# Transformer block with several attentions and a mixture of experts, 256 tokens

A Trainium2 kernel in Tile, and a series of changes to it. Each change is traced through the code, then its result is given.

Projections run as `slab` calls: weights stream over the `nc.sync` queue into `wpool`, `split` makes high and low F32R halves in `whl`, and TensorE accumulates into two PSUM banks while `Pump` interleaves generators that evacuate earlier slabs and compute attention. Many large intermediate tiles share the tag `a4` of pool `big`, which has 21 slots. After the cross attention, router logits accumulate in `lp`, and eight groups of four experts gather up to 32 tokens per expert with one-hot matmuls, apply the gated feed-forward layers and scatter the results into `YS`. Experts with more than 32 tokens are handled by two `tc.For_i` loops inside `tc.If(full > SL)`. Tile derives all semaphores from the tile accesses and hands a slot on when every accessor of its earlier tile is done.

## The kernel

This version passes the check below. Parts that the changes do not touch are left out, as marked.

~~~python
import math
from collections import deque
from contextlib import ExitStack
from functools import partial
import ml_dtypes
import numpy as np
import concourse.bass as bass
import concourse.tile as tile
from concourse import mybir
from concourse._compat import with_exitstack
F32 = mybir.dt.float32
F32R = mybir.dt.float32r
BF = mybir.dt.bfloat16
I32 = mybir.dt.int32
AF = mybir.ActivationFunctionType
OP = mybir.AluOpType
AX = mybir.AxisListType
P = 128
D = 2048
T = 256
NEG = -1e30
EPS = 1e-6
SCALE = 128.0 ** -0.5
NE = 32
SL = 32
NG = NE // 4
TWO_PI_PARTS = 6
MANUAL = False
WARM = 9
WARM0 = 9
LATER = (9,)
def _pi_parts():
    r, parts = 2.0 * math.pi, []
    for _ in range(TWO_PI_PARTS - 1):
        e = math.floor(math.log2(r)) - 5
        c = math.floor(r / 2.0 ** e) * 2.0 ** e
        parts.append(c)
        r -= c
    parts.append(r)
    return parts
_CST = {}
def _constants():
# ... lines 43 to 62 left out
def _constants_bf():
    p = np.arange(P)[:, None]
    c = np.arange(P)[None, :]
    blk = np.arange(16)[None, :]
    parts = [p == c, np.where(c > p, NEG, 0.0), np.where(p >= c, NEG, 0.0), p < c, np.ones((P, P))]
    e, f = np.arange(8)[:, None], np.arange(8)[None, :]
    ahead = np.concatenate([f < e, f > e], 1).reshape(1, P)
    parts.append(np.broadcast_to(ahead, (P, P)))
    parts += [np.where((blk < 15) & (16 * blk + 31 <= p + i * P), 0.0, NEG) for i in range(2)]
    return np.ascontiguousarray(np.concatenate(parts, 1).astype(ml_dtypes.bfloat16))
_CST_ARRAY = _constants()
_CSTB_ARRAY = _constants_bf()
class Pump:
    def __init__(self, banks):
        self.queue, self.active, self.done = deque(), [], set()
        self.banks, self.width = banks, 2
    def add(self, gen, name=None):
        self.queue.append((gen, name))
    def now(self, gen, name=None):
        self.active.insert(0, (gen, name, True))
    def step(self):
        while self.queue and sum(not x[2] for x in self.active) < self.width:
            self.active.append((*self.queue.popleft(), False))
        for it in list(self.active):
            try:
                next(it[0])
            except StopIteration:
                self.active.remove(it)
                self.done.add(it[1])
    def until(self, *names):
        for _ in range(4000):
            if all(n in self.done for n in names):
                return
            self.step()
        raise RuntimeError(f"never done: {names}")
    def wait(self, *names):
        while not all(n in self.done for n in names):
            yield
    def take(self, n=1):
        while self.banks < n:
            yield
        self.banks -= n
    def give(self, n=1):
        self.banks += n
@with_exitstack
def tile_block(ctx: ExitStack, tc: tile.TileContext, A, out, stop=None, dbg=None):
    nc = tc.nc
    mm = nc.tensor.matmul
    V, S = nc.vector, nc.scalar
    manual = ctx.enter_context(ExitStack())
    if MANUAL:
        manual.enter_context(tc.manual_schedule())
    cst = ctx.enter_context(tc.tile_pool(name="cst", bufs=1))
    gap = ctx.enter_context(tc.tile_pool(name="gap", bufs=1))
    big = ctx.enter_context(tc.tile_pool(name="big", bufs=21))
    wpool = ctx.enter_context(tc.tile_pool(name="wpool", bufs=4))
    ps = ctx.enter_context(tc.tile_pool(name="ps", bufs=4, space=bass.MemoryType.PSUM))
    sm = ctx.enter_context(tc.tile_pool(name="sm", bufs=4))
    rt = ctx.enter_context(tc.tile_pool(name="rt", bufs=1))
    gap2 = ctx.enter_context(tc.tile_pool(name="gap2", bufs=1))
    gapr = ctx.enter_context(tc.tile_pool(name="gapr", bufs=1, side="right"))
    for pool, n in ((gap, 40), (gap2, 48), (gapr, 56)):
        pool.tile([P, n], F32, name="gap")
    att_stack, whl_stack = ExitStack(), ExitStack()
    att = att_stack.enter_context(tc.tile_pool(name="att", bufs=2))
    whl = whl_stack.enter_context(tc.tile_pool(name="whl", bufs=3, side="right"))
    pump = Pump(4)
    def a4(shape, dt, name):
        return big.tile(shape, dt, name=name, tag="a4")
    def wload(ap, pool=None):
        t = (pool or wpool).tile(list(ap.shape), F32, name="w", tag="w")
        nc.sync.dma_start(t, ap)
        return t
    def tap(name, ap):
        if dbg is not None and "d_" + name in dbg:
            nc.sync.dma_start(dbg["d_" + name], ap)
    def psum(tag, name="pt"):
        return ps.tile([P, 512], F32, name=name, tag=tag)
    def tok(i):
        return slice(i * P, (i + 1) * P)
    def split(hi, lo, src, scale=None):
        if scale is None:
            S.copy(hi, src)
            V.tensor_tensor(lo, src, hi.bitcast(F32), op=OP.subtract)
        else:
            S.activation(hi, src, AF.Copy, scale=scale)
            V.scalar_tensor_tensor(lo, src, scale, hi.bitcast(F32), op0=OP.mult, op1=OP.subtract)
    gains = cst.tile([P, 4, 16], F32, name="gains")
    ct = cst.tile([P, _CST_ARRAY.shape[1]], F32, name="ct")
    ctb = cst.tile([P, _CSTB_ARRAY.shape[1]], BF, name="ctb")
    pos_i = cst.tile([P, 2], I32, name="pos_i")
    gw = att.tile([P, 16, 24], F32, name="gw", tag="sba")
    peT = cst.tile([P, 2, 32], F32, name="peT")
    w2 = cst.tile([P, 2, P], F32, name="w2")
    wr = cst.tile([P, 16, 36], F32, name="wr")
    br = cst.tile([P, 36], F32, name="br")
    def load_small():
        nc.sync.dma_start(ct, A["cst"])
        nc.sync.dma_start(ctb, A["cstb"])
        nc.sync.dma_start(pos_i, A["pos"])
        nc.sync.dma_start(peT, A["peT"])
        nc.sync.dma_start(w2, A["w2"])
        nc.sync.dma_start(gw, A["w_g"])
        nc.sync.dma_start(wr, A["w_r"])
        nc.sync.dma_start(br, A["b_r"].to_broadcast([P, 36]))
    def C(n):
        o, w = _CST[n]
        return ct[:, o:o + w]
# ... lines 171 to 175 left out
    def split_next():
# ... lines 177 to 183 left out
        wh = whl.tile([P, 2, 512], F32R, name="wh")
        wl = whl.tile([P, 2, 512], F32R, name="wl")
        j = 4 * (c % 2) + 2 * hh
        split(wh, wl, raw[c // 2][:, j:j + 2])
        halves[n] = (wh, wl)
    def next_half():
        n = st["used"]
        st["used"] += 1
        while st["split"] <= n + 2 and st["split"] < 2 * nchunks:
            split_next()
        return halves.pop(n)
    count = [0]
    def k_steps(acc, q, L, last):
        for hh in range(2):
            wh, wl = next_half()
            hi, lo = L
            for jj in range(2):
                j = 2 * hh + jj
                for i in range(2):
                    mm(acc[i], hi[:, j, tok(i)], wh[:, jj], start=q + j == 0, stop=False)
                    mm(acc[i], hi[:, j, tok(i)], wl[:, jj], start=False, stop=False)
                    mm(acc[i], lo[:, j, tok(i)], wh[:, jj], start=False, stop=last and j == 3)
                pump.step()
    def evacuate(acc, finish, name):
        me = f"slab{count[0]}"
        count[0] += 1
        def run():
            yield from finish(acc)
            pump.done.add(me)
        pump.now(run(), name)
    def slab(nq, L, finish, name, pre=None):
        if count[0] >= 2:
            pump.until(f"slab{count[0] - 2}")
        acc = [psum("acc", "acc") for _ in range(2)]
        for q in range(nq):
            if pre:
                pre(q)
            k_steps(acc, q, L[q], q == nq - 1)
        evacuate(acc, finish, name)
    def rstd_of(ss, name, keep):
        v = sm.tile([P, 2], F32, name="rv")
        V.tensor_scalar(v, ss, 1.0 / D, EPS, op0=OP.mult, op1=OP.add)
        r = keep.tile([P, 2], F32, name=name)
        S.activation(r, v, AF.Sqrt)
        V.reciprocal(r, r)
        t = sm.tile([P, 2], F32, name="rt")
        V.tensor_tensor(t, r, r, op=OP.mult)
        V.tensor_tensor(t, t, v, op=OP.mult)
        V.tensor_scalar(t, t, -0.5, 1.5, op0=OP.mult, op1=OP.add)
        V.tensor_tensor(r, r, t, op=OP.mult)
        return r
    def row_stats(name, res, key):
        ss = sm.tile([P, 2, 2], F32, name="ss")
        rows = wload(A[key])
        yield
        for h in range(2):
            for i in range(2):
                junk = att.tile([P, 1024], BF, name="junk", tag="nat")
                S.activation(junk, rows[:, h, i], AF.Square, accum_out=ss[:, i, h:h + 1])
                yield
        s2 = sm.tile([P, 2], F32, name="s2")
# ... lines 245 to 247 left out
    R = {}
    identb, causb, strb, befb, oneb, aheadb = (ctb[:, x * P:x * P + P] for x in range(6))
    cmpb = ctb[:, 6 * P:].rearrange("p (i c) -> p i c", i=2)
    cosx = cst.tile([P, 2, 32], F32, name="cosx")
    sinx = cst.tile([P, 2, 32], F32, name="sinx")
    def tables():
        pos_f = sm.tile([P, 2], F32, name="pos_f", bufs=1)
        V.tensor_copy(pos_f, pos_i)
        ang = sm.tile([P, 2, 16], F32, name="ang", bufs=1)
# ... lines 257 to 259 left out
        nrot = sm.tile([P, 2, 16], F32, name="nrot", bufs=1)
# ... lines 261 to 272 left out
    def scales():
        yield from row_stats("rx", R, "x_nat")
        R["rxs"] = cst.tile([P, 2], F32, name="rxs")
        V.tensor_scalar(R["rxs"], R["rx"], SCALE, None, op0=OP.mult)
        R["nrx"] = cst.tile([P, 2], F32, name="nrx")
        V.tensor_scalar(R["nrx"], R["rx"], -1.0, None, op0=OP.mult)
    def natural(acc, scale, n=512):
        nat = att.tile([P, 512], F32, name="nat")
        S.activation(nat[:, :n], acc, AF.Copy, scale=scale)
        return nat
    def rope(nat, i, nh):
        x = nat[:, :nh * P].rearrange("p (h d) -> p h d", h=nh)
        t1 = att.tile([P, 4, 32], F32, name="rope1")
        t2 = att.tile([P, 4, 32], F32, name="rope2")
        cb = cosx[:, i, None, :].to_broadcast([P, nh, 32])
        V.tensor_tensor(t1[:, :nh], x[:, :, 0:32], cb, op=OP.mult)
        for a, b in ((0, 16), (16, 0)):
            sb = sinx[:, i, None, a:a + 16].to_broadcast([P, nh, 16])
            V.tensor_tensor(t2[:, :nh, a:a + 16], x[:, :, b:b + 16], sb, op=OP.mult)
        V.tensor_tensor(x[:, :, 0:32], t1[:, :nh], t2[:, :nh], op=OP.add)
    def to_T(nat, n, dst, i):
        yield from pump.take()
        tp = psum("att", "tp")
        for x in range(n):
            nc.tensor.transpose(tp[:, tok(x)], nat[:, tok(x)], ident)
        yield
        V.tensor_copy(dst[:, :, tok(i)], tp[:, :n * P].rearrange("p (h t) -> p h t", h=n))
        pump.give()
    kvcT = a4([P, 4, T], F32, "kvcT")
    def fin_kvc(acc):
        yield from pump.wait("scales", "tables")
        for i in range(2):
            nat = natural(acc[i], R["rx"][:, i:i + 1])
            yield
            rope(nat, i, 2)
            yield
            yield from to_T(nat, 4, kvcT, i)
    kcT = cst.tile([P, 2, 16], F32, name="kcT")
    vc = cst.tile([16, 2, P], F32, name="vc")
    def compress():
        hid = []
        for b in range(2):
            xb = a4([P, 32, 32], F32, "xb")
            nc.gpsimd.memset(xb, 0.0)
            yield from pump.wait("kvc")
            for kv in range(2):
                src = kvcT[:, 2 * b + kv].rearrange("p (c l) -> p l c", l=16)
# ... lines 320 to 325 left out
            for h in range(2):
                w = att.tile([P, 16, P], F32, name="PT1", tag="PT1", bufs=1)
# ... lines 328 to 333 left out
            hs = att.tile([P, P], F32, name="hs")
# ... lines 335 to 339 left out
            e = sm.tile([P, 32], F32, name="he")
# ... lines 341 to 343 left out
            hd = sm.tile([P, 32], F32, name="hd")
# ... lines 345 to 358 left out
    def fin_kv(c):
        def fin(acc):
            yield from pump.wait("scales", "tables")
            for i in range(2):
                nat = natural(acc[i][:, :256], R["rx"][:, i:i + 1], 256)
                S.activation(vsw[:, i, c * 256:c * 256 + 256], acc[i][:, 256:], AF.Copy, scale=R["rx"][:, i:i + 1])
                if c == 0:
                    pump.give()
                yield
                rope(nat, i, 2)
                yield
                yield from to_T(nat, 2, kswT[:, 2 * c:2 * c + 2], i)
        return fin
    def fin_T(dst, scale, roped):
        def fin(acc):
            for i in range(2):
                nat = natural(acc[i], R[scale][:, i:i + 1])
                yield
                if roped:
                    rope(nat, i, 4)
                    yield
                yield from to_T(nat, 4, dst, i)
        return fin
    def fin_nat(dst, scale):
        def fin(acc):
            for i in range(2):
                S.activation(dst[:, i], acc[i], AF.Copy, scale=R[scale][:, i:i + 1])
                yield
        return fin
    gn = cst.tile([P, 2, 24], F32, name="gn")
    def head_gates():
# ... lines 390 to 399 left out
        gc = att.tile([64, T], F32, name="gc", bufs=1)
# ... lines 401 to 410 left out
    OA = [(a4([P, 4, T], F32R, "oh"), a4([P, 4, T], F32R, "ol")) for _ in range(2)]
    QN = [None, None]
    unit = {}
    def cmp_part(kv, i):
        h0 = kv * 4
        yield from pump.wait("compress", "head_gates", f"q{kv}")
        yield from pump.take()
        cp = psum("att", "cp")
# ... lines 419 to 423 left out
        m = sm.tile([P, 4], F32, name="cm")
        V.tensor_reduce(out=m, in_=cv, axis=AX.X, op=OP.max, negate=True)
        pc = sm.tile([P, 4, 16], F32, name="pc")
# ... lines 427 to 430 left out
        den = sm.tile([P, 4], F32, name="cden")
# ... lines 432 to 442 left out
        pcT = att.tile([16, 512], F32, name="pcT", bufs=1)
# ... lines 444 to 446 left out
    def sel_head(kv, i, hh):
        n, nb, h = (i + 1) * P, 2 * (i + 1), kv * 4 + hh
        qT = QN[kv]
        yield from pump.wait(f"q{kv}", "kv0", "kv1", "head_gates")
        if hh == 0:
            yield from pump.wait(("pv", kv - 1, i) if kv else "compress")
            unit[kv, i, "PT"] = att.tile([P, nb, 4, P], F32, name=f"PT{i}", tag=f"PT{i}", bufs=1)
        PT = unit[kv, i, "PT"]
# ... lines 455 to 460 left out
        m = sm.tile([P, 2], F32, name="m")
        V.tensor_reduce(out=m, in_=sv, axis=AX.X, op=OP.max, negate=True)
        pn = att.tile([P, 2, T], F32, name="pn", bufs=3)
        den = sm.tile([P, 2], F32, name="den")
# ... lines 465 to 481 left out
    def pv_part(kv, i):
        nb = 2 * (i + 1)
        yield from pump.wait(("cmp", kv, i), *((kv, i, hh) for hh in range(4)))
        yield from pump.take()
        PT = unit[kv, i, "PT"]
# ... lines 487 to 495 left out
    def add_nsa(kv):
        for i in range(2):
            pump.add(cmp_part(kv, i), ("cmp", kv, i))
            for hh in range(4):
                pump.add(sel_head(kv, i, hh), (kv, i, hh))
            pump.add(pv_part(kv, i), ("pv", kv, i))
    OB = [None, None]
    KQV = [None, None]
    def sb_pair(g, pr):
        yield from pump.wait(f"sk{g}", f"sq{g}", f"sv{g}")
        if g or pr:
            yield from pump.wait(("sb", g, 0) if pr else ("sb", 0, 1))
        kT, qT, v = KQV[g]
        yield from pump.take(2)
        if pr == 0:
            OB[g] = (a4([P, 4, T], F32R, "oh"), a4([P, 4, T], F32R, "ol"))
        Z, AT = [], []
# ... lines 513 to 521 left out
        E = att.tile([P, 2, 384], F32, name="sbe", bufs=1)
# ... lines 523 to 536 left out
        for x in range(2):
            AT.append(att.tile([P, 384], F32, name="sba", tag="sba"))
# ... lines 539 to 552 left out
    XL = []
    def xT_split(t, q, gi, L):
        L.append((a4([P, 4, T], F32R, "xhi"), a4([P, 4, T], F32R, "xlo")))
        for j in range(4):
            k = 4 * q + j
            split(L[q][0][:, j], L[q][1][:, j], t[:, j], gains[:, gi, k:k + 1])
            yield
    nc.sync.dma_start(gains, A["gains"])
    warm = sm.tile([P, 2], F32, name="rv")
    nc.gpsimd.memset(warm, 0.0)
    S.activation(warm, warm, AF.Square)
    zt = a4([P, 512], BF, "zt")
    nc.gpsimd.memset(zt, 0.0)
    wp = psum("acc", "wp")
    for _ in range(WARM0):
        mm(wp, zt[:, :P], zt, start=True, stop=True)
    xt = [a4([P, 4, T], F32, "xt") for _ in every]
    raw[0] = wpool.tile([P, 8, 512], F32, name="w", tag="w")
    for a, b, c in ((0, 0, 2), (1, 0, 1), (1, 1, 2), (0, 2, 4), (1, 2, 4), (1, 4, 8)):
        nc.sync.dma_start((raw[0] if a else xt[0])[:, b:c], (A["dense"] if a else A["xT"])[0][:, b:c])
    for q in range(1, 4):
        nc.sync.dma_start(xt[q], A["xT"][q])
        raw[q] = wload(A["dense"][q])
    w0 = [(whl.tile([P, 2, 512], F32R, name="wh"), whl.tile([P, 2, 512], F32R, name="wl")) for _ in range(2)]
    for j, _ in enumerate(xT_split(xt[0], 0, 0, XL)):
        n, jj = divmod(j, 2)
        split(w0[n][0][:, jj], w0[n][1][:, jj], raw[0][:, j])
    halves[0], halves[1] = w0
    st["split"] = 2
    def x_rest():
        for q in range(1, 4):
            yield from xT_split(xt[q], q, 0, XL)
# ... lines 585 to 606 left out
    for g in range(2):
# ... lines 608 to 611 left out
        for pr in range(2):
            pump.add(sb_pair(g, pr), ("sb", g, pr))
    def fin_gate(dst):
        def fin(acc):
            for i in range(2):
                S.activation(dst[:, i], acc[i], AF.Sigmoid, scale=R["rx"][:, i:i + 1])
            yield
        return fin
    GA = []
# ... lines 621 to 624 left out
    def fin_ya(s):
        def fin(acc):
            for i in range(2):
                V.tensor_tensor(GA[s][:, i], GA[s][:, i], acc[i], op=OP.mult)
            yield
        return fin
# ... lines 631 to 633 left out
    ML = []
    def fin_yb(s, gb):
        def fin(acc):
            mh, ml = a4([P, 4, T], F32R, "mh"), a4([P, 4, T], F32R, "ml")
            ML.append((mh, ml))
            for i in range(2):
                V.tensor_tensor(gb[:, i], gb[:, i], acc[i], op=OP.mult)
                V.tensor_tensor(GA[s][:, i], GA[s][:, i], gb[:, i], op=OP.add)
                yield
                yield from pump.take()
                tp = psum("att", "tp")
                for h in range(4):
                    nc.tensor.transpose(tp[:, tok(h)], GA[s][:, i, tok(h)], ident)
                yield
                split(mh[:, :, tok(i)], ml[:, :, tok(i)], tp.rearrange("p (h t) -> p h t", h=4))
                pump.give()
                yield
        return fin
    for s in every:
        gb = a4([P, 2, 512], F32, "gb")
        slab(4, XL, fin_gate(gb), f"gb{s}")
        slab(2, OB, fin_yb(s, gb), f"yb{s}")
    X1, CL = [], []
    ss1 = cst.tile([P, 2, 4], F32, name="ss1")
    def squares(xr, ss, s, acc):
        for i in range(2):
            S.activation(acc[i], xr[:, i], AF.Square, accum_out=ss[:, i, s:s + 1])
    def turn(xr, pr):
        tp = psum("att", "tp").rearrange("p (a t) -> p a t", a=2)
        for a in range(2):
            for i in range(2):
                nc.tensor.transpose(tp[:, a, tok(i)], xr[:, i, tok(2 * pr + a)], ident)
        return tp
    def fin_o(s, xr):
        def fin(acc):
            for i in range(2):
                V.tensor_tensor(xr[:, i], xr[:, i], acc[i], op=OP.add)
            yield
            ch, cl = a4([P, 4, T], F32R, "ch"), a4([P, 4, T], F32R, "cl")
            for pr in range(2):
                yield from pump.take()
                tp = turn(xr, pr)
                yield
                for a in range(2):
                    j = 2 * pr + a
                    split(ch[:, j], cl[:, j], tp[:, a], gains[:, 1, 4 * s + j:4 * s + j + 1])
                pump.give()
            CL.append((ch, cl))
            squares(xr, ss1, s, acc)
# ... lines 683 to 691 left out
    def mem_T():
        mt = wload(A["memT"])
        for q in range(4):
            yield from xT_split(mt[:, q], q, 2, MX)
            pump.done.add(f"mx{q}")
        yield from row_stats("rm", R, "mem_nat")
    def x_scale():
        s2 = sm.tile([P, 2], F32, name="s2")
        V.tensor_reduce(out=s2, in_=ss1, axis=AX.X, op=OP.add)
        yield
        r1 = rstd_of(s2, "r1", cst)
        R["r1s"] = cst.tile([P, 2], F32, name="r1s")
        V.tensor_scalar(R["r1s"], r1, SCALE, None, op0=OP.mult)
    def fin_cq(acc):
        yield from x_scale()
        yield from fin_T(qcT, "r1s", False)(acc)
    def fin_ck(acc):
        yield from pump.wait("mem")
        yield from fin_T(kmT, "rm", False)(acc)
    pump.add(mem_T(), "mem")
    slab(4, CL, fin_cq, "cq", pre=lambda q: pump.until(f"o{q}"))
    slab(4, MX, fin_ck, "ck", pre=lambda q: pump.until(f"mx{q}"))
    OC = (a4([P, 4, T], F32R, "oh"), a4([P, 4, T], F32R, "ol"))
    early = {}
    def lent(ap):
        wt = [[a4([P, 2, 512], F32, "wa") for _ in range(2)] for _ in range(2)]
        for a in range(2):
            for h in range(2):
                nc.sync.dma_start(wt[a][h], ap[:, a, 2 * h:2 * h + 2])
        return lambda a, j: wt[a][j // 2][:, j % 2]
    early[6] = lent(A["w_gu"][0, 3])
    def cross(hh):
        yield from pump.wait("cq", "ck")
        yield from pump.take()
        sp = psum("att", "sp").rearrange("p (i s) -> p i s", i=2)
        for i in range(2):
            mm(sp[:, i], qcT[:, hh, tok(i)], kmT[:, hh], start=True, stop=True)
        yield
        m = sm.tile([P, 2], F32, name="m")
        V.tensor_reduce(out=m, in_=sp, axis=AX.X, op=OP.max, negate=True)
        pn = att.tile([P, 2, T], F32, name="pn", bufs=3)
        den = sm.tile([P, 2], F32, name="den")
# ... lines 734 to 747 left out
        if hh == 0:
            unit["x"] = att.tile([P, 4, 2, T], F32, name="PT1", tag="PT1", bufs=1)
        pT = unit["x"][:, hh]
        V.tensor_copy(pT, tp)
        pump.give()
        yield from pump.wait("cv")
        yield from pump.take()
        o = psum("att", "o")
# ... lines 756 to 765 left out
    ss2 = cst.tile([P, 2, 4], F32, name="ss2")
    whole, parts = [slice(0, 512)], [slice(0, 256), slice(256, 512)]
    s2 = sm.tile([P, 2], F32, name="s2")
    V.tensor_scalar(s2, OC[0][:, 3, 0:2].bitcast(F32), 0.0, None, op0=OP.is_gt)
    S.activation(s2, s2, AF.Sqrt)
    pump.banks -= 1
    lp = psum("att", "lp")
    X2 = X1
    NT = []
    def logits(s):
        for j in range(4):
            k = 4 * s + j
            for i in range(2):
                mm(lp[:, i * 36:i * 36 + 36], NT[s][:, j, tok(i)], wr[:, k], start=k + i == 0, stop=k == 15,
                   skip_group_check=True)
    def fin_co(s):
        xr = X2[s]
        def fin(acc):
            for c in parts if s == 3 else whole:
                for i in range(2):
                    V.tensor_tensor(xr[:, i, c], xr[:, i, c], acc[i][:, c], op=OP.add)
            if s == 3:
                squares(xr, ss2, s, acc)
            yield
            NT.append(a4([P, 4, T], F32, "nt"))
            yield from pump.take(2)
            TP = [turn(xr, pr) for pr in range(2)]
            if s == 3:
                logits(2)
            else:
                yield
            for pr in range(2):
                V.tensor_tensor(NT[s][:, 2 * pr:2 * pr + 2], TP[pr],
                                gains[:, 3, 4 * s + 2 * pr:4 * s + 2 * pr + 2, None].to_broadcast([P, 2, T]), op=OP.mult)
            pump.give(2)
            if s < 3:
                squares(xr, ss2, s, acc)
            if s != 2:
                yield
                logits(s)
        return fin
    att_stack.close()
    wleft = ctx.enter_context(tc.tile_pool(name="wleft", bufs=2))
    early[7] = lent(A["w_gu"][1, 3])
    for s in every:
        slab(1, [OC], fin_co(s), f"co{s}")
    pump.until(*(f"co{s}" for s in every))
    s2 = sm.tile([P, 2], F32, name="s2")
    V.tensor_reduce(out=s2, in_=ss2, axis=AX.X, op=OP.add)
    r2 = rstd_of(s2, "r2", cst)
    def r_(shape, name):
        return rt.tile(shape, F32, name=name)
    def bc(ap, axis, shape):
        return ap.unsqueeze(axis).to_broadcast(shape)
    lg = r_([P, 2, 36], "lg")
    for i in range(2):
        V.scalar_tensor_tensor(lg[:, i], lp[:, i * 36:i * 36 + 36], r2[:, i:i + 1], br, op0=OP.mult, op1=OP.add)
    wp = psum("acc", "wp")
    mm(wp[:36, :72], lg[:, 0], lg.rearrange("p i e -> p (i e)"), start=True, stop=True)
    for _ in range(WARM):
        mm(wp, identb, ctb[:, :512], start=True, stop=True)
    def first_max(src, n, name):
        m = r_([P, 2], name + "m")
        V.tensor_reduce(out=m, in_=src, axis=AX.X, op=OP.max)
        q = r_([P, 2, n], name + "q")
        V.tensor_tensor(q, src, bc(m, 2, [P, 2, n]), op=OP.is_equal)
        dsc = bc(C("desc")[:, :n], 1, [P, 2, n])
        V.tensor_tensor(q, q, dsc, op=OP.mult)
        f = r_([P, 2], name + "f")
        V.tensor_reduce(out=f, in_=q, axis=AX.X, op=OP.max)
        V.tensor_tensor(q, dsc, bc(f, 2, [P, 2, n]), op=OP.is_equal)
        return m, q
    gm, og = first_max(lg[:, :, 0:4], 4, "g")
    og4 = bc(og, 3, [P, 2, 4, 8])
    ein4 = r_([P, 2, 4, 8], "ein4")
    ein = r_([P, 2, 8], "ein")
    V.tensor_tensor(ein4, lg[:, :, 4:36].rearrange("p i (g e) -> p i g e", g=4), og4, op=OP.mult)
    V.tensor_reduce(out=ein, in_=ein4.rearrange("p i g e -> p i e g"), axis=AX.X, op=OP.add)
    cmp = a4([P, 2, 8, 16], F32, "gs")
    for h, op in enumerate((OP.is_ge, OP.is_gt)):
        V.tensor_tensor(cmp[:, :, :, 8 * h:8 * h + 8], bc(ein, 2, [P, 2, 8, 8]), bc(ein, 3, [P, 2, 8, 8]), op=op)
    V.tensor_tensor(cmp, cmp, bc(aheadb.rearrange("p (e f) -> p e f", e=8), 1, [P, 2, 8, 16]), op=OP.mult)
    place = r_([P, 2, 8], "place")
    V.tensor_reduce(out=place, in_=cmp, axis=AX.X, op=OP.add)
    sel = rt.tile([P, 2, 4, 8], BF, name="sel")
    for i in range(2):
        V.scalar_tensor_tensor(sel[:, i], bc(place[:, i], 1, [P, 4, 8]), 2.0, bc(og[:, i], 2, [P, 4, 8]),
                               op0=OP.is_lt, op1=OP.mult)
    sel = sel.rearrange("p i g e -> p i (g e)")
    rk = psum("acc", "rk")
    mm(rk[:, 0:32], befb, sel[:, 0], start=True, stop=True)
    mm(rk[:, 32:64], oneb, sel[:, 0], start=True, stop=False)
    mm(rk[:, 32:64], befb, sel[:, 1], start=False, stop=True)
    mm(wp[:, :64], identb, sel.rearrange("p i e -> p (i e)"), start=True, stop=True)
    for _ in range(2):
        mm(wp, identb, ctb[:, :512], start=True, stop=True)
    slot = r_([P, 2, 32], "slot")
    V.scalar_tensor_tensor(slot, rk[:, :64].rearrange("p (i e) -> p i e", i=2), 1.0, sel, op0=OP.add, op1=OP.mult)
    comb4 = r_([P, 2, 4, 8], "comb")
    comb = comb4.rearrange("p i g e -> p i (g e)")
    most_i = rt.tile([P, 1], I32, name="most_i")
    count_i = rt.tile([P, 32], I32, name="count_i")
    def combine():
        eg = r_([P, 2, 4], "eg")
        V.tensor_tensor(eg, lg[:, :, 0:4], bc(gm, 2, [P, 2, 4]), op=OP.subtract)
        S.activation(eg, eg, AF.Exp)
        pg = r_([P, 2], "pg")
        V.tensor_reduce(out=pg, in_=eg, axis=AX.X, op=OP.add)
        o1, o2, m1, w2e = r_([P, 2, 8], "o1"), r_([P, 2, 8], "o2"), r_([P, 2], "m1"), r_([P, 2], "w2e")
        V.tensor_scalar(o1, place, 0.0, None, op0=OP.is_equal)
        V.tensor_reduce(out=m1, in_=ein, axis=AX.X, op=OP.max)
        V.tensor_scalar(o2, place, 1.0, None, op0=OP.is_equal)
        V.tensor_tensor(ein, ein, o2, op=OP.mult)
        V.tensor_reduce(out=w2e, in_=ein, axis=AX.X, op=OP.add)
        V.tensor_tensor(w2e, w2e, m1, op=OP.subtract)
        S.activation(w2e, w2e, AF.Exp)
        w1e = r_([P, 2], "w1e")
        V.scalar_tensor_tensor(w1e, w2e, 1.0, pg, op0=OP.add, op1=OP.mult)
        V.reciprocal(w1e, w1e)
        V.tensor_tensor(w2e, w2e, w1e, op=OP.mult)
        V.tensor_tensor(o1, o1, bc(w1e, 2, [P, 2, 8]), op=OP.mult)
        V.tensor_tensor(o2, o2, bc(w2e, 2, [P, 2, 8]), op=OP.mult)
        V.tensor_tensor(o1, o1, o2, op=OP.add)
        V.tensor_tensor(comb4, bc(o1, 2, [P, 2, 4, 8]), og4, op=OP.mult)
        rk = psum("acc", "rk")
        for i in range(2):
            mm(rk[:, 64:96], oneb, sel[:, i], start=i == 0, stop=i == 1)
        V.tensor_copy(count_i, rk[:, 64:96])
        most = r_([P, 1], "most")
        V.tensor_reduce(out=most, in_=rk[:, 64:96], axis=AX.X, op=OP.max)
        V.tensor_copy(most_i, most)
    if stop == "front":
        combine()
        for s in every:
            nc.sync.dma_start(dbg["x2"][:, :, s], X2[s])
        nc.sync.dma_start(dbg["lg"], lg)
        nc.sync.dma_start(dbg["comb"], comb)
        nc.sync.dma_start(dbg["slot"], slot)
        whl_stack.close()
        return
    whl_stack.close()
    wright = ctx.enter_context(tc.tile_pool(name="wright", bufs=1, side="right"))
    mo = ctx.enter_context(tc.tile_pool(name="mo", bufs=2, side="right"))
    slots = [wpool] * 2 + [wleft] * 2 + [wpool] * 2 + [wright]
    loaded, taken = [0], [0]
    def wnext(ap):
        n = loaded[0]
        loaded[0] += 1
        if n in early:
            return early[n]
        if n in LATER:
            return lent(ap)
        p = slots[taken[0] % len(slots)]
        taken[0] += 1
        t = wload(ap, p)
        return lambda a, j: t[:, a, j]
    XT, YS = {}, []
    def gather_unit(g, u):
        if u == 0:
            XT[g] = ([], mo.tile([P, 2, 4, SL], F32, name="pg_", bufs=1))
            for i in range(2):
                for e in range(4):
                    V.tensor_scalar(XT[g][1][:, i, e], C("iota"), slot[:, i, 4 * g + e:4 * g + e + 1],
                                    r2[:, i:i + 1], op0=OP.is_equal, op1=OP.mult)
        L, pg_ = XT[g]
        if u % 2 == 0:
            L.append(a4([P, 8, P], F32, "xt"))
        gp = psum("att", "gx").rearrange("p (a t) -> p a t", a=4)
        for a in range(4):
            for i in range(2):
                mm(gp[:, a], X2[u][:, i, tok(a)], pg_[:, i].rearrange("p e s -> p (e s)"), start=i == 0, stop=i == 1)
        V.tensor_tensor(L[u // 2][:, 4 * (u % 2):4 * (u % 2) + 4], gp,
                        gains[:, 3, 4 * u:4 * u + 4, None].to_broadcast([P, 4, P]), op=OP.mult)
    def scatter(g, pT, ds, s, c):
        if len(YS) == s:
            YS.append(a4([P, 2, 512], F32, "y"))
        for i in range(2):
            yp = psum("att", "yp")[:, c]
            for x in range(2):
                mm(yp, pT[:, i], ds[:, x], start=x == 0, stop=x == 1)
            V.tensor_tensor(YS[s][:, i, c], (X2 if g == 0 else YS)[s][:, i, c], yp, op=OP.add)
        if g == NG - 1:
            measure(s, c)
    ss3 = rt.tile([P, 2, 5], F32, name="ss3")
    GF, YG = [], []
    def final_gains():
        rows = [a4([1, 1024], F32, "gs") for _ in range(2)]
        for h in range(2):
            nc.gpsimd.dma_start(rows[h], A["g_final"][:, h * 1024:(h + 1) * 1024])
        for h in range(2):
            GF.append(a4([P, 2, 512], F32, "gf"))
            for x in range(2):
                gp = psum("att", "gp")
                mm(gp, C("nones")[0:1], rows[h][:, x * 512:(x + 1) * 512], start=True, stop=True)
                S.activation(GF[h][:, x], gp, AF.Copy, scale=-1.0)
        YG.extend(a4([P, 2, 512], F32, "yg") for _ in every)
    def measure(s, c):
        col = 4 if c.start else s
        for i in range(2):
            junk = psum("att", "junk")
            S.activation(junk[:, c], YS[s][:, i, c], AF.Square, accum_out=ss3[:, i, col:col + 1])
        for i in range(2):
            nc.gpsimd.tensor_tensor(YG[s][:, i, c], YS[s][:, i, c], GF[s // 2][:, s % 2, c], op=OP.mult)
    def placing(g):
        pcm = mo.tile([P, 2, 4, SL], F32, name="pcm", bufs=1)
        for i in range(2):
            for e in range(4):
                z = 4 * g + e
                V.tensor_scalar(pcm[:, i, e], C("iota"), slot[:, i, z:z + 1], comb[:, i, z:z + 1],
                                op0=OP.is_equal, op1=OP.mult)
        tq = psum("att", "tq")
        for i in range(2):
            nc.tensor.transpose(tq[:, tok(i)], pcm[:, i].rearrange("p e s -> p (e s)"), ident)
        pT = mo.tile([P, 2, P], F32R, name="pT")
        V.tensor_scalar(pT.rearrange("p a b -> p (a b)"), tq[:, :T], 0.0, None, op0=OP.is_gt)
        cw = mo.tile([P, 1], F32, name="cw")
        V.tensor_reduce(out=cw, in_=tq[:, :T], axis=AX.X, op=OP.add)
        return pT, cw
    pend = deque()
    for g in range(NG):
# ... lines 986 to 988 left out
        H = []
        for y in range(2):
# ... lines 991 to 1003 left out
            if y == 0:
                gs2 = a4([P, 2, 512], F32, "gs")
            gs = gs2[:, y]
            S.copy(gs, gu)
            if y == 0:
                if g == 0:
                    combine()
                pT, cw = placing(g)
            tp = psum("att", "tp").rearrange("p (f e a s) -> p f e a s", f=4, e=2, a=2)
            for f in range(4):
                nc.tensor.transpose(tp[:, f].rearrange("p e a s -> p (e a s)"), gs[:, tok(f)], ident)
            h = mo.tile([P, 4, 2, SL], F32, name="h", bufs=3)
            S.activation(h, tp[:, :, :, 0], AF.Silu)
            V.tensor_tensor(h, h, tp[:, :, :, 1], op=OP.mult)
            H.append(h)
        if last:
            V.tensor_scalar(ss3[:, 0, 0:1], H[1][:, 0, 0, 0:1], 0.0, None, op0=OP.is_gt)
            S.activation(ss3[:, 1, 0:1], ss3[:, 0, 0:1], AF.Sqrt)
        for s, c in ((s, c) for s in every for c in (parts if last and s == 3 else whole)):
            if last and s == 3:
                wl4 = wnext(A["w_dl"][c.start // 256])
                wd = [partial(wl4, e) for e in range(4)]
# ... lines 1026 to 1039 left out
    scatter(*pend.popleft())
    manual.close()
    full = nc.values_load(most_i[0:1, 0:1], min_val=0, max_val=T)
    with tc.If(full > SL):
        over = mo.tile([P, 2, 32], F32, name="over")
        V.tensor_scalar(over, slot, float(SL), None, op0=OP.is_gt)
        V.tensor_tensor(over, over, comb, op=OP.mult)
        dg = mo.tile([P, 2, P], F32, name="pT")
        tmp = mo.tile([P, 2], F32, name="tmp", bufs=1)
        for i in range(2):
            V.tensor_scalar(dg[:, i], ident, r2[:, i:i + 1], None, op0=OP.mult)
        XA = []
        for q in range(4):
            xt = a4([P, 4, T], F32, "xt")
            for j in range(4):
                gp = psum("att", "gx")
                for i in range(2):
                    mm(gp[:, tok(i)], X2[q][:, i, tok(j)], dg[:, i], start=True, stop=True)
                S.activation(xt[:, j], gp[:, :T], AF.Copy, scale=gains[:, 3, 4 * q + j:4 * q + j + 1])
            XA.append(xt)
        pairs = count_i.rearrange("p (z x) -> p z x", x=2)
        over2 = over.rearrange("p i (z x) -> p i z x", x=2)
        gu2 = A["w_gu"].rearrange("(z x) q p k j c -> z x q p (k j) c", x=2)
        dn2 = A["w_dn"].rearrange("z s p x f c -> z x s p f c")
        for x in range(2):
            with tc.For_i(0, NE // 2, 1) as z:
                here = nc.values_load(pairs[0:1, bass.ds(z, 1), x], min_val=0, max_val=T)
                with tc.If(here > SL):
                    co = mo.tile([P, 2], F32, name="co")
                    for i in range(2):
                        V.tensor_copy(co[:, i:i + 1], over2[:, i, bass.ds(z, 1), x])
                    gu = [psum("acc", "gu") for _ in range(4)]
                    for q in range(4):
                        w = wpool.tile([P, 8, 512], F32, name="w", tag="w")
# ... lines 1074 to 1079 left out
                    GS, HT = a4([P, 2, 512], F32, "gs"), a4([P, 2, 512], F32, "ds")
# ... lines 1081 to 1088 left out
                    for s in every:
                        w = wpool.tile([P, 4, 512], F32, name="w", tag="w")
# ... lines 1091 to 1100 left out
    s2 = sm.tile([P, 2], F32, name="s2")
# ... lines 1102 to 1107 left out
_IN_ORDER = [1024, 1536, 0, 512, 2048, 3608, 2584, 4632, 4120, 3096, 5144] + [5656 + 512 * s for s in range(8)]
def layout(inputs):
    f = {k: np.asarray(v) for k, v in inputs.items()}
    cc = np.ascontiguousarray
    def slabs(w, cols):
        k = w.shape[0] // 512
        return np.stack([cc(w[:, c:c + 512].reshape(k, 4, P, 512).transpose(0, 2, 1, 3)) for c in cols])
    def halves(x):
        return cc(x.reshape(2, P, 2, 1024).transpose(1, 2, 0, 3))
    def tr(x):
        return cc(x.T.reshape(4, 4, P, T).transpose(0, 2, 1, 3))
# ... lines 1119 to 1133 left out
    A = {
# ... lines 1135 to 1153 left out
def kernel(**inputs):
    import concourse.bacc as _bacc
    from concourse.bass_utils import run_bass_kernel_spmd as _run
    arrays = layout(inputs)
    nc = _bacc.Bacc("TRN2", target_bir_lowering=False, num_devices=1, dynamic_dma_scratch_size=2048)
    A = {n: nc.dram_tensor("in_" + n, a.shape, mybir.dt.from_np(a.dtype), kind="ExternalInput").ap()
         for n, a in arrays.items()}
    out = nc.dram_tensor("out", (2, P, D), F32, kind="ExternalOutput").ap()
    with tile.TileContext(nc) as tc:
        tile_block(tc, A, out)
    r = _run(nc, [{"in_" + n: a for n, a in arrays.items()}], core_ids=[0])
    return r.results[0]["out"].reshape(1, T, D)
~~~

## The check

Each version is built for the chip and then run in the instruction-level simulator with its race detector on. The run must end, and the outputs must be finite and agree with the reference within bounds. A version can fail by a data race (a PSUM bank conflict among them), a semaphore race, a deadlock, NaN or inf, wrong values, a read of memory that it has not written, or a refusal by the build. The simulator fills memory that was never written with NaN and refuses most reads of bytes that still belong to an earlier tile. Tile gives a tile its slot at its first write; tiles of one tag take their slots in the order in which the code first writes them, while other ready work may be reordered; a deadlock over slots is found when the kernel is built.

## Change 1, to the kernel above

~~~diff
--- before.py
+++ after.py
@@ -26,9 +26,8 @@
 NG = NE // 4
 TWO_PI_PARTS = 6
 MANUAL = False
-WARM = 9
+WARM = 7
 WARM0 = 9
-LATER = (9,)
 def _pi_parts():
     r, parts = 2.0 * math.pi, []
     for _ in range(TWO_PI_PARTS - 1):
@@ -121,7 +120,7 @@
     rt = ctx.enter_context(tc.tile_pool(name="rt", bufs=1))
     gap2 = ctx.enter_context(tc.tile_pool(name="gap2", bufs=1))
     gapr = ctx.enter_context(tc.tile_pool(name="gapr", bufs=1, side="right"))
-    for pool, n in ((gap, 40), (gap2, 48), (gapr, 56)):
+    for pool, n in ((gap, 40), (gap2, 80), (gapr, 56)):
         pool.tile([P, n], F32, name="gap")
     att_stack, whl_stack = ExitStack(), ExitStack()
     att = att_stack.enter_context(tc.tile_pool(name="att", bufs=2))
@@ -810,6 +809,7 @@
     for s in every:
         slab(1, [OC], fin_co(s), f"co{s}")
     pump.until(*(f"co{s}" for s in every))
+    early[9] = lent(A["w_gu"][3, 0])
     s2 = sm.tile([P, 2], F32, name="s2")
     V.tensor_reduce(out=s2, in_=ss2, axis=AX.X, op=OP.add)
     r2 = rstd_of(s2, "r2", cst)
@@ -913,8 +913,6 @@
         loaded[0] += 1
         if n in early:
             return early[n]
-        if n in LATER:
-            return lent(ap)
         p = slots[taken[0] % len(slots)]
         taken[0] += 1
         t = wload(ap, p)
~~~

The change issues the load of `A["w_gu"][3, 0]` as `early[9]` right after the `co` slabs instead of inside `wnext`, drops `LATER`, lowers `WARM` to 7 and widens the `gap2` tile to 80. Two things are to be checked: whether the four `wa` tiles find `a4` slots whose release depends on no later write, and whether the `wnext` call numbered 9 asks for exactly `A["w_gu"][3, 0]`.

`X2` (four tiles), `early[6]` and `early[7]` (four `wa` each) hold twelve of the 21 `a4` slots until the expert groups run, which leaves nine. Of these `OC` takes two and `NT` four. `OC` is last read by the matmuls of the `co` slabs and `NT[s]` by `logits(s)`, all issued before `pump.until(*(f"co{s}" for s in every))` returns. The four new tiles wait on earlier work only. With them 16 slots are held, and the other five take `cmp`, the first group's two `xt` and `gs2`.

The printed keys fix the numbering. `early[6]` is `A["w_gu"][0, 3]` and `early[7]` is `A["w_gu"][1, 3]`, so one pass over `y` takes eight loads, two experts per quarter: n = 8y + 2q + x. Call 9 is y = 1, q = 0, x = 1, hence expert 3, quarter 0.

`wnext` raises `loaded` before it looks in `early`, and a lent load never touched `taken`, so the rotation over `slots` stays. The same `lent` builds the same views, and call 9 receives its weights.

Verdict: it passes the check.

Result: the version passed the check.

## Change 2, to the kernel above

~~~diff
--- before.py
+++ after.py
@@ -1061,8 +1061,8 @@
         over2 = over.rearrange("p i (z x) -> p i z x", x=2)
         gu2 = A["w_gu"].rearrange("(z x) q p k j c -> z x q p (k j) c", x=2)
         dn2 = A["w_dn"].rearrange("z s p x f c -> z x s p f c")
-        for x in range(2):
-            with tc.For_i(0, NE // 2, 1) as z:
+        with tc.For_i(0, NE // 2, 1) as z:
+            for x in range(2):
                 here = nc.values_load(pairs[0:1, bass.ds(z, 1), x], min_val=0, max_val=T)
                 with tc.If(here > SL):
                     co = mo.tile([P, 2], F32, name="co")
~~~

The change swaps the two overflow loops, so that one `tc.For_i` over `z` holds the bodies for both values of `x`. Two things are to be checked: whether `pairs`, `over2`, `gu2` and `dn2` still name the same expert for every `z` and `x`, and whether the second body's `co`, `gu`, `w`, `GS` and `HT` obtain slots that the first body has released.

`pairs[0:1, bass.ds(z, 1), x]` is column 2z + x of `count_i`. `over2` splits the columns of `over` alike, `gu2` maps `(z x)` to index 2z + x, and `dn2` takes pair z, member x. The swap visits each of the 16 × 2 combinations once, so every view still names expert 2z + x.

`co` has two slots in `mo`, and the `gu` and `w` tiles of one body already fill the four slots of their tags in either order. `GS` and `HT` use `a4`, with 21 slots. `X2`, `YS`, `YG` and `XA` hold four each and `GF` two, 18 in all. `X2` is read inside the enclosing `tc.If`, `XA` feeds the loop, and overflow changes `YS`, so `YG` must be formed again from `YS` and `GF`. Three slots are free.

The loop is one control-flow block and starts only when as many slots are free as its body uses: two `GS` and two `HT`, four. A hand-over between the bodies would come after that start. The loop waits for a fourth slot, whose holder is released only beyond the loop, and the build deadlocks at a `gs` tile.

Verdict: it deadlocks.

Result: the version deadlocked.

~~~text
DeadlockException: Deadlock detected!
Tile gs_9276 (needed by I-9170, BassTileLoopBlock from kernel.py::1064) is waiting for a slot of tag 'a4' of pool 'big' (bufs=21); only 18 of that tag's slots are held (by gf_8293, gf_8300, x1_4356, x1_4512, x1_4672, x1_4832, xt_9102, xt_9119, xt_9136, xt_9153, y_6312, y_6356, y_6399, y_6429, yg_8307, yg_8308, yg_8309, yg_8310), but this control-flow block can't start until as many are free as its body uses.
If the tiles on a line above must be live at the same time, raise bufs= for their tag or give some of them another tag.
  line 1162, in kernel: with tile.TileContext(nc) as tc:
~~~

## Change 3, on top of change 1

~~~diff
--- before.py
+++ after.py
@@ -560,12 +560,13 @@
     warm = sm.tile([P, 2], F32, name="rv")
     nc.gpsimd.memset(warm, 0.0)
     S.activation(warm, warm, AF.Square)
+    xw = wpool.tile([P, 16, T], F32, name="w", tag="w")
+    xt = [xw[:, 4 * q:4 * q + 4] for q in every]
     zt = a4([P, 512], BF, "zt")
     nc.gpsimd.memset(zt, 0.0)
     wp = psum("acc", "wp")
     for _ in range(WARM0):
         mm(wp, zt[:, :P], zt, start=True, stop=True)
-    xt = [a4([P, 4, T], F32, "xt") for _ in every]
     raw[0] = wpool.tile([P, 8, 512], F32, name="w", tag="w")
     for a, b, c in ((0, 0, 2), (1, 0, 1), (1, 1, 2), (0, 2, 4), (1, 2, 4), (1, 4, 8)):
         nc.sync.dma_start((raw[0] if a else xt[0])[:, b:c], (A["dense"] if a else A["xT"])[0][:, b:c])
@@ -712,8 +713,9 @@
     slab(4, MX, fin_ck, "ck", pre=lambda q: pump.until(f"mx{q}"))
     OC = (a4([P, 4, T], F32R, "oh"), a4([P, 4, T], F32R, "ol"))
     early = {}
-    def lent(ap):
-        wt = [[a4([P, 2, 512], F32, "wa") for _ in range(2)] for _ in range(2)]
+    def lent(ap, pool=None):
+        wt = [[(pool if pool and a and h else big).tile([P, 2, 512], F32, name="wa", tag="a4") for h in range(2)]
+              for a in range(2)]
         for a in range(2):
             for h in range(2):
                 nc.sync.dma_start(wt[a][h], ap[:, a, 2 * h:2 * h + 2])
@@ -810,6 +812,11 @@
         slab(1, [OC], fin_co(s), f"co{s}")
     pump.until(*(f"co{s}" for s in every))
     early[9] = lent(A["w_gu"][3, 0])
+    whl_stack.close()
+    wright = ctx.enter_context(tc.tile_pool(name="wright", bufs=1, side="right"))
+    more = ctx.enter_context(tc.tile_pool(name="more", bufs=1, side="right"))
+    early[10] = lent(A["w_gu"][2, 1], more)
+    mo = ctx.enter_context(tc.tile_pool(name="mo", bufs=1))
     s2 = sm.tile([P, 2], F32, name="s2")
     V.tensor_reduce(out=s2, in_=ss2, axis=AX.X, op=OP.add)
     r2 = rstd_of(s2, "r2", cst)
@@ -835,6 +842,8 @@
         V.tensor_reduce(out=f, in_=q, axis=AX.X, op=OP.max)
         V.tensor_tensor(q, dsc, bc(f, 2, [P, 2, n]), op=OP.is_equal)
         return m, q
+    one = rt.tile([P, 64], F32, name="one", tag="one")
+    nc.gpsimd.memset(one, 1.0)
     gm, og = first_max(lg[:, :, 0:4], 4, "g")
     og4 = bc(og, 3, [P, 2, 4, 8])
     ein4 = r_([P, 2, 4, 8], "ein4")
@@ -860,18 +869,21 @@
     for _ in range(2):
         mm(wp, identb, ctb[:, :512], start=True, stop=True)
     slot = r_([P, 2, 32], "slot")
-    V.scalar_tensor_tensor(slot, rk[:, :64].rearrange("p (i e) -> p i e", i=2), 1.0, sel, op0=OP.add, op1=OP.mult)
+    V.scalar_tensor_tensor(slot, rk[:, :64].rearrange("p (i e) -> p i e", i=2), one[:, 0:1], sel, op0=OP.add, op1=OP.mult)
     comb4 = r_([P, 2, 4, 8], "comb")
     comb = comb4.rearrange("p i g e -> p i (g e)")
     most_i = rt.tile([P, 1], I32, name="most_i")
     count_i = rt.tile([P, 32], I32, name="count_i")
     def combine():
-        eg = r_([P, 2, 4], "eg")
+        room = rt.tile([P, 64], F32, name="room", tag="one")
+        def cut(a, n):
+            return room[:, a:a + 2 * n].rearrange("p (i e) -> p i e", i=2)
+        eg = cut(0, 4)
         V.tensor_tensor(eg, lg[:, :, 0:4], bc(gm, 2, [P, 2, 4]), op=OP.subtract)
         S.activation(eg, eg, AF.Exp)
-        pg = r_([P, 2], "pg")
+        pg = room[:, 8:10]
         V.tensor_reduce(out=pg, in_=eg, axis=AX.X, op=OP.add)
-        o1, o2, m1, w2e = r_([P, 2, 8], "o1"), r_([P, 2, 8], "o2"), r_([P, 2], "m1"), r_([P, 2], "w2e")
+        o1, o2, m1, w2e = cut(16, 8), cut(32, 8), room[:, 10:12], room[:, 12:14]
         V.tensor_scalar(o1, place, 0.0, None, op0=OP.is_equal)
         V.tensor_reduce(out=m1, in_=ein, axis=AX.X, op=OP.max)
         V.tensor_scalar(o2, place, 1.0, None, op0=OP.is_equal)
@@ -879,7 +891,7 @@
         V.tensor_reduce(out=w2e, in_=ein, axis=AX.X, op=OP.add)
         V.tensor_tensor(w2e, w2e, m1, op=OP.subtract)
         S.activation(w2e, w2e, AF.Exp)
-        w1e = r_([P, 2], "w1e")
+        w1e = room[:, 14:16]
         V.scalar_tensor_tensor(w1e, w2e, 1.0, pg, op0=OP.add, op1=OP.mult)
         V.reciprocal(w1e, w1e)
         V.tensor_tensor(w2e, w2e, w1e, op=OP.mult)
@@ -901,11 +913,7 @@
         nc.sync.dma_start(dbg["lg"], lg)
         nc.sync.dma_start(dbg["comb"], comb)
         nc.sync.dma_start(dbg["slot"], slot)
-        whl_stack.close()
         return
-    whl_stack.close()
-    wright = ctx.enter_context(tc.tile_pool(name="wright", bufs=1, side="right"))
-    mo = ctx.enter_context(tc.tile_pool(name="mo", bufs=2, side="right"))
     slots = [wpool] * 2 + [wleft] * 2 + [wpool] * 2 + [wright]
     loaded, taken = [0], [0]
     def wnext(ap):
@@ -918,13 +926,15 @@
         t = wload(ap, p)
         return lambda a, j: t[:, a, j]
     XT, YS = {}, []
+    def hot(dst, g, weight):
+        shape = [P, 2, 4, SL]
+        V.tensor_tensor(dst, bc(bc(C("iota"), 1, [P, 4, SL]), 1, shape), bc(slot[:, :, 4 * g:4 * g + 4], 3, shape),
+                        op=OP.is_equal)
+        V.tensor_tensor(dst, dst, weight, op=OP.mult)
     def gather_unit(g, u):
         if u == 0:
             XT[g] = ([], mo.tile([P, 2, 4, SL], F32, name="pg_", bufs=1))
-            for i in range(2):
-                for e in range(4):
-                    V.tensor_scalar(XT[g][1][:, i, e], C("iota"), slot[:, i, 4 * g + e:4 * g + e + 1],
-                                    r2[:, i:i + 1], op0=OP.is_equal, op1=OP.mult)
+            hot(XT[g][1], g, bc(bc(r2, 2, [P, 2, 4]), 3, [P, 2, 4, SL]))
         L, pg_ = XT[g]
         if u % 2 == 0:
             L.append(a4([P, 8, P], F32, "xt"))
@@ -965,12 +975,8 @@
         for i in range(2):
             nc.gpsimd.tensor_tensor(YG[s][:, i, c], YS[s][:, i, c], GF[s // 2][:, s % 2, c], op=OP.mult)
     def placing(g):
-        pcm = mo.tile([P, 2, 4, SL], F32, name="pcm", bufs=1)
-        for i in range(2):
-            for e in range(4):
-                z = 4 * g + e
-                V.tensor_scalar(pcm[:, i, e], C("iota"), slot[:, i, z:z + 1], comb[:, i, z:z + 1],
-                                op0=OP.is_equal, op1=OP.mult)
+        pcm = mo.tile([P, 2, 4, SL], F32, name="pcm", tag="pcm")
+        hot(pcm, g, bc(comb[:, :, 4 * g:4 * g + 4], 3, [P, 2, 4, SL]))
         tq = psum("att", "tq")
         for i in range(2):
             nc.tensor.transpose(tq[:, tok(i)], pcm[:, i].rearrange("p e s -> p (e s)"), ident)
@@ -1010,7 +1016,7 @@
             tp = psum("att", "tp").rearrange("p (f e a s) -> p f e a s", f=4, e=2, a=2)
             for f in range(4):
                 nc.tensor.transpose(tp[:, f].rearrange("p e a s -> p (e a s)"), gs[:, tok(f)], ident)
-            h = mo.tile([P, 4, 2, SL], F32, name="h", bufs=3)
+            h = mo.tile([P, 4, 2, SL], F32, name="h", bufs=2)
             S.activation(h, tp[:, :, :, 0], AF.Silu)
             V.tensor_tensor(h, h, tp[:, :, :, 1], op=OP.mult)
             H.append(h)
~~~

The change moves `xt` into a `wpool` tile, opens `wright` and a single-buffered `mo` earlier beside a new pool `more`, preloads `early[10]`, builds one-hots with `hot`, and shares a slot between `one` and `room`. Two things are to be checked: whether `raw[3]` gets a `w` slot without depending on work behind it, and whether each `pT` is last read by `scatter` before the next `placing` writes its slot.

The `w` tag of `wpool` has four slots, first written by `xw`, `raw[0]`, `raw[1]` and `raw[2]`, so `raw[3]` needs one back. `nc.sync.dma_start(xt[q], A["xT"][q])` precedes `raw[q] = wload(A["dense"][q])` even at q = 3, so `xw` is fully loaded ahead of it. The `xT_split` readers of `xw` need only `xw`, `gains`, loaded first, and eight `a4` tiles beside `zt`. None of them needs `raw[3]`, so `xw` is released and the load proceeds.

`mo` now has one slot for `pT`. The next `pT` gets it when every `mm(yp, pT[:, i], ds[:, x], ...)` of the earlier group is done. A `scatter` still in `pend` reads its own group's `pT` and `ds` and a residual tile, nothing from the next `pT`. `tq` meanwhile holds one of four `att` banks, so `yp` finds a bank, and the last `scatter` precedes `dg`.

`one` is last read in forming `slot`, before `room` is written in `combine`. The preloads put 12 + 3 `wa` and four `X2` tiles in `a4`, 19 of 21; `cmp` gives its slot back once `place` is formed, and `early[6]` and `early[7]` free eight after the first products, which need only two `xt`.

Verdict: it passes the check.

Result: the version passed the check.

## Change 4, on top of change 1

~~~diff
--- before.py
+++ after.py
@@ -26,7 +26,7 @@
 NG = NE // 4
 TWO_PI_PARTS = 6
 MANUAL = False
-WARM = 7
+WARM = 9
 WARM0 = 9
 def _pi_parts():
     r, parts = 2.0 * math.pi, []
@@ -120,7 +120,7 @@
     rt = ctx.enter_context(tc.tile_pool(name="rt", bufs=1))
     gap2 = ctx.enter_context(tc.tile_pool(name="gap2", bufs=1))
     gapr = ctx.enter_context(tc.tile_pool(name="gapr", bufs=1, side="right"))
-    for pool, n in ((gap, 40), (gap2, 80), (gapr, 56)):
+    for pool, n in ((gap, 40), (gap2, 72), (gapr, 56)):
         pool.tile([P, n], F32, name="gap")
     att_stack, whl_stack = ExitStack(), ExitStack()
     att = att_stack.enter_context(tc.tile_pool(name="att", bufs=2))
@@ -918,13 +918,15 @@
         t = wload(ap, p)
         return lambda a, j: t[:, a, j]
     XT, YS = {}, []
+    def hot(dst, g, weight):
+        shape = [P, 2, 4, SL]
+        V.tensor_tensor(dst, bc(bc(C("iota"), 1, [P, 4, SL]), 1, shape), bc(slot[:, :, 4 * g:4 * g + 4], 3, shape),
+                        op=OP.is_equal)
+        V.tensor_tensor(dst, dst, weight, op=OP.mult)
     def gather_unit(g, u):
         if u == 0:
             XT[g] = ([], mo.tile([P, 2, 4, SL], F32, name="pg_", bufs=1))
-            for i in range(2):
-                for e in range(4):
-                    V.tensor_scalar(XT[g][1][:, i, e], C("iota"), slot[:, i, 4 * g + e:4 * g + e + 1],
-                                    r2[:, i:i + 1], op0=OP.is_equal, op1=OP.mult)
+            hot(XT[g][1], g, bc(bc(r2, 2, [P, 2, 4]), 3, [P, 2, 4, SL]))
         L, pg_ = XT[g]
         if u % 2 == 0:
             L.append(a4([P, 8, P], F32, "xt"))
~~~

The change builds `pg_` with two broadcast `V.tensor_tensor` calls in a new `hot` instead of eight `V.tensor_scalar` calls, and sets `WARM` to 9 and the `gap2` tile to 72. Two things are to be checked: whether the nested `bc` views pair each `pg_` element with its own `iota`, `slot` and `r2` values, and whether both writes of `pg_` complete before the matmuls in `gather_unit` read it.

`bc` is `ap.unsqueeze(axis).to_broadcast(shape)`. `C("iota")` is [P, 32]; two insertions at axis 1 give [P, 2, 4, 32] and keep s as the moving index. `slot[:, :, 4 * g:4 * g + 4]` is [P, 2, 4] and repeats along axis 3, and `r2` is [P, 2] and repeats along e and s. Element (i, e, s) is therefore (`iota`[s] equals `slot`[i, 4g + e]) times `r2`[i], the pair of operations that each `V.tensor_scalar` applied.

The first `V.tensor_tensor` writes all 256 columns of `pg_`, the second reads and rewrites them, and the matmuls come after `hot` in `gather_unit`. The Trainium skill's page on VectorE modes says the DRAIN does not make a same-engine read after write safe and that a semaphore does; Tile derives one from the accesses to `dst`, and the matmuls wait for the second write alike. Both inputs start at partition 0, so the page's hang condition on different quadrants does not arise.

`pg_` has `bufs=1`, so the next group's `hot` waits for this group's 32 matmuls. `WARM` counts warm matmuls into `wp`, and `gap2` shrinks by 32 bytes a partition.

Verdict: it passes the check.

Result: the version passed the check.

## Change 5, on top of change 1

~~~diff
--- before.py
+++ after.py
@@ -26,7 +26,7 @@
 NG = NE // 4
 TWO_PI_PARTS = 6
 MANUAL = False
-WARM = 7
+WARM = 9
 WARM0 = 9
 def _pi_parts():
     r, parts = 2.0 * math.pi, []
@@ -120,7 +120,7 @@
     rt = ctx.enter_context(tc.tile_pool(name="rt", bufs=1))
     gap2 = ctx.enter_context(tc.tile_pool(name="gap2", bufs=1))
     gapr = ctx.enter_context(tc.tile_pool(name="gapr", bufs=1, side="right"))
-    for pool, n in ((gap, 40), (gap2, 80), (gapr, 56)):
+    for pool, n in ((gap, 40), (gap2, 72), (gapr, 56)):
         pool.tile([P, n], F32, name="gap")
     att_stack, whl_stack = ExitStack(), ExitStack()
     att = att_stack.enter_context(tc.tile_pool(name="att", bufs=2))
@@ -789,20 +789,34 @@
             NT.append(a4([P, 4, T], F32, "nt"))
             yield from pump.take(2)
             TP = [turn(xr, pr) for pr in range(2)]
-            if s == 3:
-                logits(2)
-            else:
-                yield
+            yield
             for pr in range(2):
                 V.tensor_tensor(NT[s][:, 2 * pr:2 * pr + 2], TP[pr],
                                 gains[:, 3, 4 * s + 2 * pr:4 * s + 2 * pr + 2, None].to_broadcast([P, 2, T]), op=OP.mult)
             pump.give(2)
-            if s < 3:
-                squares(xr, ss2, s, acc)
-            if s != 2:
-                yield
-                logits(s)
+            squares(xr, ss2, s, acc)
+            yield
+            logits(s)
         return fin
+    def fin_last(acc):
+        xr = X2[3]
+        yield from pump.wait("co2")
+        NT.append(a4([P, 4, T], F32, "nt"))
+        yield from pump.take(2)
+        TP = [psum("att", "tp").rearrange("p (a t) -> p a t", a=2) for _ in range(2)]
+        for i in range(2):
+            for c in parts if i else whole:
+                V.tensor_tensor(xr[:, i, c], xr[:, i, c], acc[i][:, c], op=OP.add)
+            squares(xr, ss2, 3, acc, [i])
+            for pr in range(2):
+                for a in range(2):
+                    nc.tensor.transpose(TP[pr][:, a, tok(i)], xr[:, i, tok(2 * pr + a)], ident)
+            for pr in range(2):
+                V.tensor_tensor(NT[3][:, 2 * pr:2 * pr + 2, tok(i)], TP[pr][:, :, tok(i)],
+                                gains[:, 3, 12 + 2 * pr:14 + 2 * pr, None].to_broadcast([P, 2, P]), op=OP.mult)
+            logits(3, [i])
+        pump.give(2)
+        yield
     att_stack.close()
     wleft = ctx.enter_context(tc.tile_pool(name="wleft", bufs=2))
     early[7] = lent(A["w_gu"][1, 3])
~~~

The change gives `fin_co` one common tail of `squares`, `yield` and `logits` for every `s`, defines `fin_last`, and sets `WARM` to 9 and the `gap2` tile to 72. Two things are to be checked: whether every executed call of `squares` and `logits` matches its definition's parameters, and whether column 3 of `ss2` holds one sum of squares per row after all `squares` calls for `s == 3`.

`squares(xr, ss, s, acc)` and `logits(s)` take four parameters and one. `fin_co` calls `squares(xr, ss2, s, acc)` and `logits(s)`, which match. The calls with an extra `[i]` stand only in the body of `fin_last`, and the slab loop passes `fin_co(s)` for all four `s`, so that body never runs. `logits` now runs once for each `s`, 16 values of `k` in all. The single `start=True`, at `k + i == 0`, belongs to `logits(0)`, which `fin_co(0)` reaches at its fourth resumption; the four `pump.step()` calls of the next slab provide these.

For `s == 3` the retained `if s == 3:` branch calls `squares`, and the common tail calls it again. Both read the same finished `xr`, since only the transposes read it in between. `accum_out` stores its sum: `row_stats` aims it at a fresh `ss`, and `measure`, in column 0, at `ss3` values that a comparison and its square root had set to 0 or 1. The second store leaves the same sum in column 3 of `ss2`. Both writes to `acc[i]` follow the additions that read it.

Verdict: it passes the check.

Result: the version passed the check.

## Change 6, on top of change 3

~~~diff
--- before.py
+++ after.py
@@ -203,6 +203,16 @@
                     mm(acc[i], hi[:, j, tok(i)], wl[:, jj], start=False, stop=False)
                     mm(acc[i], lo[:, j, tok(i)], wh[:, jj], start=False, stop=last and j == 3)
                 pump.step()
+    def k_last(acc, L):
+        held = [next_half() for _ in range(2)]
+        hi, lo = L
+        for i in range(2):
+            for j in range(4):
+                wh, wl = (t[:, j % 2] for t in held[j // 2])
+                mm(acc[i], hi[:, j, tok(i)], wh, start=j == 0, stop=False)
+                mm(acc[i], hi[:, j, tok(i)], wl, start=False, stop=False)
+                mm(acc[i], lo[:, j, tok(i)], wh, start=False, stop=j == 3)
+                pump.step()
     def evacuate(acc, finish, name):
         me = f"slab{count[0]}"
         count[0] += 1
@@ -210,14 +220,17 @@
             yield from finish(acc)
             pump.done.add(me)
         pump.now(run(), name)
-    def slab(nq, L, finish, name, pre=None):
+    def slab(nq, L, finish, name, pre=None, steps=None):
         if count[0] >= 2:
             pump.until(f"slab{count[0] - 2}")
         acc = [psum("acc", "acc") for _ in range(2)]
         for q in range(nq):
             if pre:
                 pre(q)
-            k_steps(acc, q, L[q], q == nq - 1)
+            if steps:
+                steps(acc, L[q])
+            else:
+                k_steps(acc, q, L[q], q == nq - 1)
         evacuate(acc, finish, name)
     def rstd_of(ss, name, keep):
         v = sm.tile([P, 2], F32, name="rv")
@@ -655,8 +668,8 @@
         slab(2, OB, fin_yb(s, gb), f"yb{s}")
     X1, CL = [], []
     ss1 = cst.tile([P, 2, 4], F32, name="ss1")
-    def squares(xr, ss, s, acc):
-        for i in range(2):
+    def squares(xr, ss, s, acc, halves=range(2)):
+        for i in halves:
             S.activation(acc[i], xr[:, i], AF.Square, accum_out=ss[:, i, s:s + 1])
     def turn(xr, pr):
         tp = psum("att", "tp").rearrange("p (a t) -> p a t", a=2)
@@ -773,28 +786,22 @@
     lp = psum("att", "lp")
     X2 = X1
     NT = []
-    def logits(s):
+    def logits(s, halves=range(2)):
         for j in range(4):
-            k = 4 * s + j
-            for i in range(2):
-                mm(lp[:, i * 36:i * 36 + 36], NT[s][:, j, tok(i)], wr[:, k], start=k + i == 0, stop=k == 15,
+            c = 4 * s + j
+            for i in halves:
+                mm(lp[:, i * 36:i * 36 + 36], NT[s][:, j, tok(i)], wr[:, c], start=c + i == 0, stop=c == 15,
                    skip_group_check=True)
     def fin_co(s):
         xr = X2[s]
         def fin(acc):
-            for c in parts if s == 3 else whole:
-                for i in range(2):
-                    V.tensor_tensor(xr[:, i, c], xr[:, i, c], acc[i][:, c], op=OP.add)
-            if s == 3:
-                squares(xr, ss2, s, acc)
+            for i in range(2):
+                V.tensor_tensor(xr[:, i], xr[:, i], acc[i], op=OP.add)
             yield
             NT.append(a4([P, 4, T], F32, "nt"))
             yield from pump.take(2)
             TP = [turn(xr, pr) for pr in range(2)]
-            if s == 3:
-                logits(2)
-            else:
-                yield
+            yield
             for pr in range(2):
                 V.tensor_tensor(NT[s][:, 2 * pr:2 * pr + 2], TP[pr],
                                 gains[:, 3, 4 * s + 2 * pr:4 * s + 2 * pr + 2, None].to_broadcast([P, 2, T]), op=OP.mult)
@@ -850,7 +857,7 @@
     ein = r_([P, 2, 8], "ein")
     V.tensor_tensor(ein4, lg[:, :, 4:36].rearrange("p i (g e) -> p i g e", g=4), og4, op=OP.mult)
     V.tensor_reduce(out=ein, in_=ein4.rearrange("p i g e -> p i e g"), axis=AX.X, op=OP.add)
-    cmp = a4([P, 2, 8, 16], F32, "gs")
+    cmp = mo.tile([P, 2, 8, 16], F32, name="cmp", tag="pcm")
     for h, op in enumerate((OP.is_ge, OP.is_gt)):
         V.tensor_tensor(cmp[:, :, :, 8 * h:8 * h + 8], bc(ein, 2, [P, 2, 8, 8]), bc(ein, 3, [P, 2, 8, 8]), op=op)
     V.tensor_tensor(cmp, cmp, bc(aheadb.rearrange("p (e f) -> p e f", e=8), 1, [P, 2, 8, 16]), op=OP.mult)
@@ -866,7 +873,7 @@
     mm(rk[:, 32:64], oneb, sel[:, 0], start=True, stop=False)
     mm(rk[:, 32:64], befb, sel[:, 1], start=False, stop=True)
     mm(wp[:, :64], identb, sel.rearrange("p i e -> p (i e)"), start=True, stop=True)
-    for _ in range(2):
+    for _ in range(4):
         mm(wp, identb, ctb[:, :512], start=True, stop=True)
     slot = r_([P, 2, 32], "slot")
     V.scalar_tensor_tensor(slot, rk[:, :64].rearrange("p (i e) -> p i e", i=2), one[:, 0:1], sel, op0=OP.add, op1=OP.mult)
@@ -942,8 +949,11 @@
         for a in range(4):
             for i in range(2):
                 mm(gp[:, a], X2[u][:, i, tok(a)], pg_[:, i].rearrange("p e s -> p (e s)"), start=i == 0, stop=i == 1)
-        V.tensor_tensor(L[u // 2][:, 4 * (u % 2):4 * (u % 2) + 4], gp,
-                        gains[:, 3, 4 * u:4 * u + 4, None].to_broadcast([P, 4, P]), op=OP.mult)
+        dst, gain = L[u // 2][:, 4 * (u % 2):4 * (u % 2) + 4], gains[:, 3, 4 * u:4 * u + 4, None].to_broadcast([P, 4, P])
+        if g == 0 and u == 0:
+            V.scalar_tensor_tensor(dst, gp, one[:, 0:1], gain, op0=OP.mult, op1=OP.mult)
+        else:
+            V.tensor_tensor(dst, gp, gain, op=OP.mult)
     def scatter(g, pT, ds, s, c):
         if len(YS) == s:
             YS.append(a4([P, 2, 512], F32, "y"))
~~~

The change adds `k_last` and optional `steps` and `halves` arguments, removes `s == 3` branches from `fin_co`, moves `cmp` to the `pcm` tag, adds two warm matmuls, and reads `one` in `gather_unit`. Two things are to be checked: whether `squares` and `logits` run for all four `s` before `ss2` and `lp` are read, and whether `one` is last read before `room` takes its slot.

`fin_co` loses the branch that called `squares` for `s == 3` before the transposes, and the branch that called `logits(2)`. Its tail is untouched: `if s < 3:` guards `squares(xr, ss2, s, acc)`, and `if s != 2:` guards `logits(s)`. The slab loop still passes `fin_co(s)` four times, and `k_last` stays unused because `steps` is `None`. So `squares` runs for s = 0, 1, 2 and writes columns 0 to 2 of `ss2`, six of its eight values per partition; `ss2[:, :, 3]` is never written. After the `co` slabs, `V.tensor_reduce(out=s2, in_=ss2, axis=AX.X, op=OP.add)` reads all eight, and the run stops there. On a chip, leftover bytes would enter `r2` and could spoil the normalization.

`logits` runs for 0, 1 and 3, so `lp` misses k = 8 to 11. That second fault gives finite wrong logits, which only the final comparison could show, so `ss2` is met first.

`one` is last read in `gather_unit` at g = 0, u = 0. That read needs nothing from `room`, whose first write waits for the release of `one`, so this place holds.

Verdict: it reads memory that it has not written, or goes out of bounds.

Result: the version read memory that it had not written, or went out of bounds.

~~~text
RuntimeError: Attempt to read data for sbuf tensor ss2_5634 (id: 821) accessed memory that's partially uninitialized
~~~
